# Two-layer token mixer followed by capacity-routed mixture-of-experts blocks

A Trainium2 kernel in Tile, and a series of changes to it. Each change is traced through the code, then its result is given.

The kernel runs two layers, each a mixer with attention, Fourier and pooling branches followed by a block of 16 experts with 96 slots each; layer 0 updates 512 tokens and layer 1 updates 256. Weights arrive as chunks through `Stream`, whose order a dry run records, and the tensor engine multiplies high and low fp16 parts into PSUM. In layer 0 the first 14 experts store their rows in a DRAM tile `ydram`, which indirect DMAs gather per token, while the last two are added through matmuls; layer 1 accumulates all sixteen in PSUM. Tokens beyond a slot count are served by extra rounds in a runtime loop. Pools with tagged slots hold the buffers, and the framework derives the waits from each instruction's reads and writes.

## The inputs

The reference program's inputs, by name, type and shape:

~~~text
x: float32 [1, 256, 1024]
c: float32 [1, 1024]
ctx: float32 [1, 256, 1024]
c_ctx: float32 [1024]
w_ada: float32 [2, 1024, 6144]
b_ada: float32 [2, 6144]
norm1: float32 [2, 1024]
norm2: float32 [2, 1024]
w_in: float32 [2, 1024, 2560]
q_gain: float32 [2, 64]
k_gain: float32 [2, 64]
sink: float32 [2, 8]
pool_w: float32 [2, 4, 128, 128]
pool_scale: float32 [2, 512]
w_branch: float32 [2, 4, 512, 1024]
w_gate: float32 [2, 4, 1024, 1024]
b_gate: float32 [2, 4, 1024]
w_out: float32 [2, 1024, 1024]
router_w: float32 [1024, 16]
router_bias: float32 [16]
w1: float32 [2, 16, 1024, 512]
w3: float32 [2, 16, 1024, 512]
w2: float32 [2, 16, 512, 1024]
norm_f: float32 [1024]
~~~

## The kernel

This version passes the check below. Parts that the changes do not touch are left out, as marked.

~~~python
from contextlib import ExitStack
import numpy as np
import concourse.bass as bass
import concourse.tile as tile
from concourse import mybir
F32 = mybir.dt.float32
F16 = mybir.dt.float16
I32 = mybir.dt.int32
U32 = mybir.dt.uint32
AF = mybir.ActivationFunctionType
ALU = mybir.AluOpType
AX = mybir.AxisListType
PSUM = bass.MemoryType.PSUM
DEPTH = 2
D = 1024
KD = D // 128
T = 256
NTOK = 512
HD = 64
NE = 16
EPG = 4
CAP = 96
SLOTS = EPG * CAP
LATE = 2
EPS = 1e-6
WS = 512.0
AS = 16.0
DS = 1.0 / (WS * AS)
TS = 16.0
GS = 4.0
PSC = 1024.0
ATT_SCALE = HD ** -0.5
POOL_WINDOWS = (2, 4, 8, 16)
BIG = 4096.0
CH = 2048
NSTG = 4
NEXT = (7, 7)
WHOLE = ((15,), (3, 7, 11))
RAW = ("ada", "raw")
NWSP = 3
SPREAD = (1, 2)
NCOL_L = 102
CONST_PARTS = (
    ("ident", 128), ("blk2", 2), ("sel2", 2),
    ("slot", CAP), ("rank0", 4), ("invc", 64),
)
NF = 65
NT = 386
STAGED_PARTS = (("cos", T), ("sin", T), ("dftc", 2 * NF), ("dftt", 2 * NT), ("tri", 128), ("mask01", 128), ("mask10", 128))
# ... lines 50 to 55 left out
CONST_AT, NCONST = offsets(CONST_PARTS)
STAGED_AT, NSTAGED = offsets(STAGED_PARTS)
def shape_constants():
# ... lines 59 to 62 left out
    pos = np.stack([tok // 64, tok % 64])
    freq = 10000.0 ** (-np.arange(0, 32, 2, dtype=np.float64) / 32)
    d = p % 64
    ang = pos[d // 32] * freq[d % 16][:, None]
    c["cos"] = np.cos(ang)
    c["sin"] = np.sin(ang) * np.where(d % 32 < 16, -1.0, 1.0)[:, None]
    c["blk2"] = (p[:, None] // 64 == np.arange(2)).astype(np.float64)
    c["sel2"] = (p[:, None] % 32 == np.arange(2)).astype(np.float64)
    c["tri"] = (p[:, None] < p[None, :]).astype(np.float64)
    c["slot"] = np.tile(np.arange(CAP), (128, 1))
    c["rank0"] = np.tile(3 - np.arange(4), (128, 1))
# ... lines 74 to 77 left out
    ct = np.concatenate([np.cos(b), np.sin(b[:, 1:129]), -np.sin(b[:, 1:129])], 1) * TS
    c["dftt"] = ct.reshape(2, 128, NT).transpose(1, 0, 2).reshape(128, 2 * NT)
    c["mask01"] = np.where(p[None, :] > p[:, None], -60000.0, 0.0)
    c["mask10"] = np.where(p[None, :] < p[:, None], -60000.0, 0.0)
# ... lines 82 to 86 left out
    c["invc"] = np.tile(edge.reshape(1, 64), (128, 1))
    pack = lambda parts: np.ascontiguousarray(np.concatenate([c[n] for n, _ in parts], 1).astype(np.float32))
    return pack(CONST_PARTS), pack(STAGED_PARTS)
SIDE0 = ((0, 2), (0, 4), (0, 3), (1, 1), (1, 0), (1, 2), (1, 4))
SIDE1 = ((1, 3),)
GAP = (2, 2)
BACK = 3
HX = (9, 10)
EV = ((3, 3, 3), (3, 3, 3))
MORE = (1, 1)
LASTING = ("posm", "cw", "cb", "nri", "sp", "se", "ch16")
MLOOK = 2
TURN = 0
class Dry:
    def __getattr__(self, name):
        return self
    def __call__(self, *args, **kwargs):
        return self
    def __getitem__(self, key):
        return self
    def __gt__(self, other):
        return self
    def __enter__(self):
        return self
    def __exit__(self, *args):
        return False
class Pool:
    def __init__(self, pool, bufs):
        self.pool, self.bufs = pool, bufs
    def tile(self, shape, dt, name, tag=None):
        tag = tag or name
        return self.pool.tile(shape, dt, name=name, tag=tag, bufs=self.bufs.get(tag, 1))
def k8(t):
    return t.rearrange("p (k c) -> p k c", k=KD)
def k4(t):
    return t.rearrange("p (k c) -> p k c", k=4)
def chunk_width(spec):
    return 1024 if spec[0] == "half" else 4 * spec[4] if spec[0] in ("rows", "raw", "heads") else CH
def chunk_of(spec, w):
    kind, _, idx, c0 = spec[:4]
    for i in idx:
        w = w[i]
    n = {"half": 128, "cols": 256, "ada": 256, "q": 512}.get(kind) or spec[4]
    w = w[:, c0:c0 + n]
    if kind == "q":
        w = w.reshape(KD, 128, 2, 2, 2, HD)[:, :, :, spec[4]]
        return w.transpose(1, 0, 3, 2, 4).reshape(128, CH)
    if kind == "heads":
        return w.reshape(2, 4, HD, n).transpose(0, 2, 1, 3).reshape(128, 4 * n)
    return w.reshape(-1, 128, n).transpose(1, 0, 2).reshape(128, -1)
class Stream:
    def __init__(self, kn, key, look, ring=None):
# ... lines 139 to 144 left out
    def free(self, j):
        return j < self.cur if self.order[j][0] in RAW else j < self.split
    def fill(self):
        while self.dma < len(self.order):
            j = self.dma
            spec = self.order[j]
            ring, cap, pool = "stage", NSTG, self.kn.stg
            if self.ring:
                ring, cap, pool = "ext", self.kn.next, self.kn.ext
            elif self.kn.ext is not None and spec[0] != "ada" and spec[1] in ("w1", "w2", "w3"):
                n = sum(1 for i in range(j) if self.order[i][1] in ("w1", "w2", "w3"))
                pos = (n - sum(1 for x in HX if x < n)) % (NSTG + self.kn.next + self.kn.spare)
                if n in HX:
                    if not self.kn.h_free:
                        return
                    ring, cap, pool = ("hH", "hL")[HX.index(n)], 1, self.kn.big
                elif pos < self.kn.next:
                    ring, cap, pool = "ext", self.kn.next, self.kn.ext
                elif pos < self.kn.next + self.kn.spare:
                    ring, cap, pool = "X1", 1, self.kn.big
            prev = self.last.setdefault((ring, id(pool)), [])
            if len(prev) >= cap and not self.free(prev[-cap]):
                return
            prev.append(j)
            st = pool.tile([128, CH], F32, name=ring)
            self.load(spec, st)
            self.stage[j] = st
            self.dma += 1
    def load(self, spec, st):
        A, sp = self.kn.A, self.kn.nc.sync
        if self.behind:
# ... lines 176 to 194 left out
    def emit(self, j):
        spec, st = self.order[j], self.stage[j]
        if self.piece == 0:
# ... lines 198 to 202 left out
            self.tiles[j] = tuple(pool.tile([128, CH], F16, name=n) for n in ("whi", "wlo"))
# ... lines 204 to 210 left out
        if done:
            self.piece = 0
            self.split += 1
            self.stage.pop(j)
    def get(self, *spec):
        self.cur += 1
        j = self.cur
        if self.dry:
            self.order.append(spec)
            return Dry() if spec[0] in RAW else (Dry(), Dry())
        assert self.order[j] == spec, (self.order[j], spec)
        self.tiles.pop(j - 1, None)
        while self.split <= j:
            if self.order[self.split][0] in RAW:
                self.split += 1
                continue
            if self.split >= self.dma:
                self.fill()
            self.emit(self.split)
        self.fill()
        assert self.dma > j
        if spec[0] in RAW:
            st = self.stage.pop(j)
            return k8(st) if spec[0] == "ada" else k4(st[:, 0:4 * spec[4]])
        hi, lo = self.tiles[j]
        if spec[0] in ("rows", "heads"):
            n = 4 * spec[4]
            return k4(hi[:, 0:n]), k4(lo[:, 0:n])
        if spec[0] == "half":
            return k8(hi[:, 0:1024]), k8(lo[:, 0:1024])
        return k8(hi), k8(lo)
def run_all(g):
    for _ in g:
        pass
# ... lines 245 to 252 left out
def chain(*gens):
    for g in gens:
        yield from g
class Kernel:
    def __init__(self, tc, A, out, orders, places=None, dry=False):
        self.places = places if places is not None else Dry()
        self.tc, self.A, self.out, self.orders, self.dry = tc, A, out, orders, dry
# ... lines 260 to 273 left out
    def body(self):
        with ExitStack() as ctx:
            self.setup(ctx)
            for l in range(DEPTH):
                self.layer(l)
    def setup(self, ctx):
        tc, nc, A = self.tc, self.nc, self.A
        act, dve, sp = nc.scalar, nc.vector, nc.sync
        def pool(name, space=None, bufs=None, waits=None):
            kw = {} if space is None else {"space": space}
            return Pool(ctx.enter_context(tc.tile_pool(name=name, bufs=1, **kw)), bufs or {})
# ... lines 285 to 292 left out
        self.cst = const.tile([128, NCONST], F32, "cst")
        self.cols = const.tile([128, 16 + DEPTH * NCOL_L], F32, "cols")
# ... lines 295 to 301 left out
        self.ss = const.tile([128, 4, 4], F32, "ss")
        self.rnorm = const.tile([128, 4], F32, "rnorm")
        self.cpad = const.tile([128, 2 * KD + 32], F32, "cpad")
        dve.memset(self.cpad, 0.0)
        act.activation(self.cpad[:, 0:2 * KD].rearrange("p (k r) -> p k r", r=2), self.cols[:, 0:16].rearrange("p (k r) -> p k r", r=2), AF.Silu)
        C = self.C
        for name, src in (("id16", "ident"), ("sel16", "sel2"), ("blk16", "blk2")):
            a, b = CONST_AT[src]
            t = const.tile([128, b - a], F16, name)
            dve.tensor_copy(t, C(src))
            setattr(self, name, t)
        self.bigI = const.tile([128, 128], F16, "bigI")
        dve.tensor_scalar(self.bigI, C("ident"), 32768.0, None, op0=ALU.mult)
        self.mods, self.gcols, self.stat_n = {}, {}, {}
    def load_x(self, queue):
        Xs = [self.big.tile([128, 2, D], F32, f"X{i}") for i in range(2)]
        self.xt = lambda t: Xs[t // 2][:, t % 2]
        for t in range(4):
            src = self.A["x"][0] if t < 2 else self.A["ctx"][0]
            queue.dma_start(self.xt(t), src[(t % 2) * 128:(t % 2 + 1) * 128, :])
    def table_load(self, lo, hi):
        st = self.wk.tile([128, 512], F32, "tabs", tag="t2")
        self.after(self.nc.vector.memset(st[:, 0:1], 0.0))
        self.nc.scalar.dma_start(st[:, 0:hi - lo], self.A["staged"][:, lo:hi])
        return st
# ... lines 327 to 330 left out
    def dft_tables(self, staged, const):
        for name, srcs in (("dftt", staged[0:2]), ("dftc", staged[2:3])):
            a, b = STAGED_AT[name]
            hi = const.tile([128, b - a], F16, name + "h")
            lo = const.tile([128, b - a], F16, name + "l")
# ... lines 336 to 339 left out
    def other_tables(self):
# ... lines 341 to 345 left out
        for n in ("mask01", "mask10", "tri"):
            a, b = STAGED_AT[n]
            m = const.tile([128, 128], F16, n)
# ... lines 349 to 351 left out
        self.ones16 = const.tile([128, 128], F16, "ones16")
        dve.memset(self.ones16, 1.0)
        rwst = self.wk.tile([128, KD, 16], F32, "rwst", tag="t2")
        act.dma_start(rwst, A["router_w"].rearrange("(k p) e -> p k e", p=128))
        self.rw = const.tile([128, KD, 2, 16], F16, "rw")
        self.split(self.rw[:, :, 0, :], self.rw[:, :, 1, :], rwst, WS)
        self.rb = const.tile([128, 16], F32, "rb")
        self.row_load(self.rb, A["router_bias"], 16)
    def C(self, name, lo=0, hi=None):
        a, b = CONST_AT[name]
        return self.cst[:, a + lo:(b if hi is None else a + hi)]
# ... lines 363 to 367 left out
    def after(self, ins):
        if not self.dry:
            self.tc.keep_in_program_order(ins)
    def row_load(self, dst, src, n):
        if self.dry:
            return
        self.nc.scalar.dma_start(dst, bass.AP(tensor=src.tensor, offset=src.offset, ap=[[0, 128], [1, n]]))
    def mm(self, shape=(128, 512), dt=F32, name="mm"):
        return self.ps.tile(list(shape), dt, name)
    def rsqrt(self, dst, v, n):
        dve, sm = self.nc.vector, self.sm
        h = sm.tile([128, n], I32, "rs_h")
        dve.tensor_single_scalar(h, v.bitcast(I32), 1, op=ALU.logical_shift_right)
        y = sm.tile([128, n], F32, "rs_y")
        dve.tensor_scalar(y.bitcast(I32), h, -1.0, 1597463007.0, op0=ALU.mult, op1=ALU.add)
        t = sm.tile([128, n], F32, "rs_t")
# ... lines 384 to 387 left out
    def ada(self, l, which, tick=True):
# ... lines 389 to 391 left out
        raw = const.tile([128, KD, 2] + [2] * gate, F16 if gate else F32, f"ada{which}_{l}")
# ... lines 393 to 397 left out
        def second(c, ph, pl):
# ... lines 399 to 404 left out
            part = self.sm.tile([128, 2, 2], F32, "gpart") if gate else raw[:, c * 2:c * 2 + 2, :]
# ... lines 406 to 418 left out
        for c in range(4):
# ... lines 420 to 429 left out
            ph = self.wk.tile([128, 256], F16, "adah", tag="t2")
            pl = self.wk.tile([128, 256], F16, "adal", tag="t2")
# ... lines 432 to 437 left out
    def gate_rows(self, dst, l, n, r, k0, nk):
        nc = self.nc
        for k in range(k0, k0 + nk, 4):
            m = min(4, k0 + nk - k)
            ps = self.mm()
            for i in range(m):
                for u in range(2):
                    nc.tensor.matmul(ps[:, i * 128:(i + 1) * 128],
                                     self.gcols[l, n][u][:, k + i, r:r + 1].to_broadcast([128, 128]), self.id16,
                                     start=u == 0, stop=u == 1)
            nc.scalar.activation(dst[:, (k - k0) * 128:(k - k0 + m) * 128], ps[:, 0:m * 128], AF.Copy, scale=1.0 / AS)
    def x_stat(self, t, part, lo, n):
        junk = self.wk.tile([128, 512], F32, "junk", tag="t2")
        self.nc.scalar.activation(junk[:, 0:n], self.xt(t)[:, lo:lo + n], AF.Square, accum_out=self.ss[:, t, part:part + 1])
    def rstd(self, r, t0, t1, parts):
        dve, sm = self.nc.vector, self.sm
        v = sm.tile([128, t1 - t0], F32, "ssv")
# ... lines 455 to 457 left out
    def norm_mod(self, *args, **kw):
        run_all(self.norm_steps(*args, **kw))
        return self.h
    def norm_steps(self, l, n, ntok, parts=0, ahead=0):
# ... lines 462 to 464 left out
        hH = self.big.tile([128, KD, NTOK], F16, "hH")
        hL = self.big.tile([128, KD, NTOK], F16, "hL")
# ... lines 467 to 470 left out
        dg = wk.tile([128, 4, 128], F32, "diag", tag="t2")
# ... lines 472 to 482 left out
        for k in range(KD):
# ... lines 484 to 486 left out
            h32 = wk.tile([128, 512], F32, "h32", tag="t2")
# ... lines 488 to 492 left out
            yield
    def mm3(self, ps, wH, wL, xH, xL, nk, first=True, last=True, k0=0):
        pe = self.nc.tensor
        for k in range(k0, nk):
            pe.matmul(ps, wH(k), xH(k), start=first and k == 0, stop=False)
            pe.matmul(ps, wH(k), xL(k), start=False, stop=False)
            pe.matmul(ps, wL(k), xH(k), start=False, stop=last and k == nk - 1)
    def layer(self, l):
# ... lines 501 to 522 left out
        with ExitStack() as scope:
            self.lay = Pool(scope.enter_context(self.tc.tile_pool(name=f"lay{l}", bufs=1)), {})
# ... lines 525 to 527 left out
    def mixer(self, l, nq, side):
        nc, tc, A, W, wk, sm = self.nc, self.tc, self.A, self.W, self.wk, self.sm
        pe, act, dve = nc.tensor, nc.scalar, nc.vector
        C, LC, split, mm3 = self.C, self.LC, self.split, self.mm3
        full = nq == NTOK
        nst = nq // T
        hH, hL = self.h if full else self.norm_mod(l, 1, NTOK, 0, 2)
        scope = ExitStack()
        at = Pool(scope.enter_context(tc.tile_pool(name=f"att{l}", bufs=1)),
                  {"pmH": 3, "pmL": 3, "a2": 3, "P": 3, "pt": 2 - full, "E": 3, "G": 2})
        def feat_part(ps, w, sl, n, k0, k1):
            mm3(ps[:, 0:n], lambda k: w[0][:, k, sl], lambda k: w[1][:, k, sl],
                lambda k: hH[:, k, 0:n], lambda k: hL[:, k, 0:n], k1, k0=k0, last=k1 == KD)
        def feat(ps, w, sl, n, halves=False):
            if halves and n == NTOK:
                feat_part(ps, w, sl, n, 0, 4)
                W.tick()
                yield
                feat_part(ps, w, sl, n, 4, KD)
            else:
# ... lines 548 to 551 left out
        def rope(q32):
            shf = at.tile([128, T], F32, "ropes", tag="a2")
# ... lines 554 to 557 left out
        def project(kind, cq):
            glob = kind == "b"
            if glob:
                turns = at.tile([128, 2, T], F32, "turns")
# ... lines 562 to 567 left out
            P = {}
            if glob:
                gain = sm.tile([128, 2], F32, "gain")
                dve.tensor_scalar(gain[:, 0:1], LC(l, "qg"), AS * DS, None, op0=ALU.mult)
                dve.tensor_scalar(gain[:, 1:2], LC(l, "kg"), AS * DS, None, op0=ALU.mult)
            def squares(ps, n):
                sq = at.tile([128, 512], F32, "sq", tag="a2")
                act.activation(sq[:, 0:n], ps[:, 0:n], AF.Square, scale=4.0 * DS)
                sh = wk.tile([128, 512], F16, "sqh", tag="t2")
                sl = wk.tile([128, 512], F16, "sql", tag="t2")
# ... lines 578 to 583 left out
            def inv_rms(dst, src, n):
                v = sm.tile([128, 32], F32, "qkv")
# ... lines 586 to 590 left out
            k32 = at.tile([128, 512], F32, "k32", tag="G")
# ... lines 592 to 599 left out
            vH = at.tile([128, 4, 128], F16, "vH")
            vL = at.tile([128, 4, 128], F16, "vL")
            split(vH, vL, pv, AS * DS)
            if glob:
                pk = self.mm((128, 4, 2))
                sums(lambda t: pk[:, t, :], sqk, NTOK)
                rsk = sm.tile([128, 4, 2], F32, "rsk")
                inv_rms(rsk.rearrange("p t a -> p (t a)"), pk.rearrange("p t a -> p (t a)"), 8)
                rks = at.tile([128, 4, 2, HD], F32, "rk", tag="G")
                dve.tensor_copy(rks, rsk.unsqueeze(3).to_broadcast([128, 4, 2, HD]))
            else:
                nsink = sm.tile([128, 8], F32, "nsink")
                sink = sm.tile([128, 8], F32, "sink")
# ... lines 613 to 615 left out
            kd = [(at.tile([128, 512], F16, f"kH{a}"), at.tile([128, 512], F16, f"kL{a}")) for a in range(2)]
# ... lines 617 to 628 left out
            qst = at.tile([128, 8, nq], F16, "qs")
            if glob:
                pq = self.ps.tile([128, nq // 128, 4, 2], F32, "pq", tag="pst")
            pend = None
            for j in range(4):
# ... lines 634 to 643 left out
                q32 = at.tile([128, 512], F32, "q32", tag="a2")
# ... lines 645 to 653 left out
            def q_scales():
                sums(lambda t: pq[:, t, 3, :], pend, nq)
                n = nq // 128 * 8
                rs = sm.tile([128, nq // 128, 4, 2], F32, "qkr")
# ... lines 658 to 662 left out
        def attention(P, br, fill):
# ... lines 664 to 666 left out
            def turn():
                if turns:
                    o, i = turns.pop(0)
                    if not self.dry:
                        nc.sync.dma_start_transpose(out=o, in_=i)
            def pair(st, j):
                n = 4 * st + j
                if full:
                    t = self.big.tile([128, CH], F32, "pair", tag=f"X{n % 2}")
                    return t.bitcast(F16).rearrange("p (a c) -> p a c", a=2)
                return at.tile([128, 2, CH], F16, "pt")
            def scores(u):
# ... lines 679 to 682 left out
                mx = sm.tile([128, 2], F32, "mx")
                Ss = []
                for qt in range(2):
                    S = self.ps.tile([128, nk], F32, "S")
# ... lines 687 to 697 left out
                nm = sm.tile([128, 2], F32, "nm")
# ... lines 699 to 704 left out
                E = [at.tile([128, 512], F32, "E") for _ in range(2)]
                ls = sm.tile([128, 2], F32, "ls")
# ... lines 707 to 710 left out
                if not glob:
                    es = sm.tile([128, 2], F32, "es")
# ... lines 713 to 715 left out
                r = sm.tile([128, 2], F32, "rl")
                dve.reciprocal(r, ls)
                p = at.tile([128, 4 * 512], F16, "P")
# ... lines 719 to 727 left out
            def values(st, j):
                nkt = 4 if st == 0 else 2
                kt0 = 4 - nkt
                po = self.ps.tile([128, T], F32, "po", tag="pst")
# ... lines 732 to 739 left out
            scores(units[0])
            next(fill, None)
            for n in range(len(units) + BACK):
                if n + 1 < len(units):
# ... lines 744 to 746 left out
                next(fill, None)
                if TURN == 1:
                    turn()
                next(fill, None)
                if TURN == 2:
                    turn()
                u = units[n - BACK]
                if n >= BACK and u[2] == 1:
                    values(u[0], u[1])
        brs = {}
        def new_br(i):
            brs[i] = (self.big.tile([128, 4, NTOK], F16, f"brH{i}", tag="br"),
                      self.big.tile([128, 4, NTOK], F16, f"brL{i}", tag="br"))
            return brs[i]
        def fourier():
# ... lines 762 to 766 left out
            for n in range(6):
                if n < 4:
# ... lines 769 to 772 left out
                    f[n] = [wk.tile([128, 512], F16, f"f{i}", tag="t2") for i in range(2)]
                    split(f[n][0][:, 0:nq], f[n][1][:, 0:nq], ps[:, 0:nq], AS * DS)
                    yield
                if n >= 2:
                    g = n - 2
                    GH, GL = G.pop(g)
# ... lines 779 to 789 left out
                    o32 = wk.tile([128, 2, T], F32, "dft", tag="t2")
                    B = po[:, 0:nst, 129:256]
# ... lines 792 to 797 left out
                if 1 <= n < 5:
                    fH, fL = f.pop(n - 1)
                    gg = [at.tile([128, 4, 2 * NF], F16, f"G{i}", tag="G") for i in range(2)]
# ... lines 801 to 809 left out
        def pool_weights():
            pwst = wk.tile([128, 4, 128], F32, "pwst", tag="t2")
            act.dma_start(pwst, A["pool_w"][l].rearrange("g c e -> c g e"))
            pooled["w"] = pwH, pwL = [at.tile([128, 4, 128], F16, n) for n in ("pwH", "pwL")]
            split(pwH, pwL, pwst, WS)
            pooled["s"] = psl = sm.tile([128, 4], F32, "psl")
            dve.tensor_scalar(psl, LC(l, "pscale"), AS * DS, None, op0=ALU.mult)
        def pool_group(g):
            w = W.get("half", "w_in", (l,), 512 + g * 128)
            ps = self.mm()
            yield from feat(ps, w, slice(0, 128), nq, True)
            pH = at.tile([128, 512], F16, "pmH")
            pL = at.tile([128, 512], F16, "pmL")
            win = POOL_WINDOWS[g]
            e = win // 2
            for st in range(nst):
                buf = [at.tile([128, T + 16], F32, f"pool{i}") for i in range(2)]
                p0 = at.tile([128, T], F32, "poolp", tag="a2")
                dve.memset(buf[0][:, 0:8], 0.0)
                dve.memset(buf[0][:, T + 8:T + 16], 0.0)
                act.activation(buf[0][:, 8:T + 8], ps[:, st * T:st * T + T], AF.Copy, scale=AS * DS)
                act.activation(p0, ps[:, st * T:st * T + T], AF.Copy, scale=AS * DS)
                cur, hi, lo, d = 1, T + 16, 1, 1
                dve.tensor_tensor(buf[1][:, 1:hi], buf[0][:, 0:hi - 1], buf[0][:, 1:hi], op=ALU.add)
                for _ in range(g):
                    nlo, nhi = lo + d, hi - d
                    dve.tensor_tensor(buf[1 - cur][:, nlo:nhi], buf[cur][:, nlo - d:nhi - d],
                                      buf[cur][:, nlo + d:nhi + d], op=ALU.add)
                    cur, lo, hi, d = 1 - cur, nlo, nhi, d * 2
                sv = buf[cur][:, 8:T + 8]
                dve.tensor_tensor(sv[:, 0:e], sv[:, 0:e], C("invc", 16 * g, 16 * g + e), op=ALU.mult)
                if e > 1:
                    dve.tensor_tensor(sv[:, T - e + 1:T], sv[:, T - e + 1:T],
                                      C("invc", 16 * g + 8, 16 * g + 7 + e), op=ALU.mult)
                dve.scalar_tensor_tensor(p0, sv, 1.0 / win, p0, op0=ALU.mult, op1=ALU.subtract)
                split(pH[:, st * T:st * T + T], pL[:, st * T:st * T + T], p0, 1.0)
                yield
            pooled[g] = pH, pL
        def pool_front():
            pool_weights()
            for g in range(3):
                yield from pool_group(g)
        def pool_back():
            bH, bL = new_br(3)
            pwH, pwL = pooled["w"]
            psl = pooled["s"]
            def mix(g):
                pH, pL = pooled.pop(g)
                po = self.mm()
                mm3(po[:, 0:nq], lambda k: pwH[:, g, :], lambda k: pwL[:, g, :],
                    lambda k: pH[:, 0:nq], lambda k: pL[:, 0:nq], 1)
                act.activation(bH[:, g, 0:nq], po[:, 0:nq], AF.Copy, scale=psl[:, g:g + 1])
                dve.scalar_tensor_tensor(bL[:, g, 0:nq], po[:, 0:nq], psl[:, g:g + 1], bH[:, g, 0:nq],
                                         op0=ALU.mult, op1=ALU.subtract)
            mix(0)
            yield
            last = pool_group(3)
            for g in range(1, 3):
                next(last, None)
                mix(g)
                yield
            yield from last
            mix(3)
            pooled["done"] = True
        mg = self.lay.tile([128, KD, nq], F32, "merged")
        hb = sm.tile([128, 32], F32, "hbg")
        dve.tensor_scalar(hb, LC(l, "bgate"), 0.5, None, op0=ALU.mult)
        def gated(i, first=False):
# ... lines 878 to 885 left out
            for mp in range(4):
                w = W.get("cols", "w_gate", (l, i), mp * 256)
                gts = []
                for u in range(2):
# ... lines 890 to 892 left out
                    gt = wk.tile([128, 512], F32, "gate", tag="t2")
# ... lines 894 to 912 left out
        P = project("b", 1024)
# ... lines 914 to 916 left out
        P = project("c", 1792)
# ... lines 918 to 925 left out
        self.mp = Pool(self.moe_scope.enter_context(tc.tile_pool(name=f"moe{l}", bufs=1)), {"Dg": 1 if full else 2, "ext": NEXT[l], "yHL": 2, "whi": MORE[l], "wlo": MORE[l]})
# ... lines 927 to 930 left out
        mH = [self.big.tile([128, 4, NTOK], F16, f"mH{u}", tag="br") for u in range(2)]
        mL = [self.big.tile([128, 4, NTOK], F16, f"mL{u}", tag="br") for u in range(2)]
# ... lines 933 to 936 left out
        for c in range(4):
# ... lines 938 to 940 left out
            g1 = wk.tile([128, nst, 256], F32, "g1", tag="t2")
            for r in range(nst):
                self.gate_rows(g1[:, r, :], l, 1, r, 2 * c, 2)
            for t in range(nq // 128):
# ... lines 945 to 949 left out
                y = wk.tile([128, 256], F32, "y", tag="t2")
# ... lines 951 to 956 left out
    def moe(self, l, nt, side):
# ... lines 958 to 963 left out
        def h2_tile():
            f = self.lay.tile([128, KD, nt], F32, "merged").rearrange("p k c -> p (k c)").bitcast(F16)
# ... lines 966 to 968 left out
        def turn(k, pin):
            tp = self.ps.tile([128, 2 * ntt, 128], F16, "h2t", tag="pst")
            for n, h in enumerate((hH, hL)):
                for t in range(ntt):
                    pe.transpose(tp[:, n * ntt + t, :], h[:, k, cs(t)], self.id16)
            a = act.copy(h2v[:, :, k, :], tp)
            if pin:
                tc.keep_in_program_order(a)
# ... lines 977 to 986 left out
        def small(name, shape, dt=F32):
            if name in LASTING:
                return sm.tile([128] + shape, dt, name)
            n = int(np.prod(shape))
            if room["at"] + n > 1024:
                room["t"], room["at"] = self.big.tile([128, 1024], F32, "small", tag="br"), 0
# ... lines 993 to 999 left out
        TT = dve.tensor_tensor
# ... lines 1001 to 1012 left out
        h2d = self.dram.tile([128, 2 * ntt * D], F16, "h2d")
# ... lines 1014 to 1067 left out
        def one_hot(g):
            Dg = mp.tile([128, ntt, EPG, CAP], F16, "Dg")
# ... lines 1070 to 1104 left out
        sp_ = small("sp", [2, ntt])
        se_ = small("se", [2, ntt])
        for r in range(2):
            TT(tmp, flat(rk[r]), pos, op=ALU.mult)
            dve.tensor_reduce(sp_[:, r, :], tmp, axis=AX.X, op=ALU.add)
            dve.scalar_tensor_tensor(tmp, flat(rk[r]), float(CAP), C("slot", 0, 16).unsqueeze(1).to_broadcast([128, ntt, 16]),
                                     op0=ALU.mult, op1=ALU.mult)
            dve.tensor_reduce(se_[:, r, :], tmp, axis=AX.X, op=ALU.add)
        pe_all = ntt == 2
        early = 0 if pe_all else NE - LATE
        whole = WHOLE[l]
        if early:
            ydram = self.dram.tile([early * CAP, D], F32, "ydram")
        def experts(W, hot0, h2):
            xg, hot, ys_of, acc = {}, {0: hot0}, {}, {}
            mid = {}
            def dispatch(g):
                if g not in hot:
                    hot[g] = one_hot(g)
                Dg = hot[g]
                if g % 2 == 1:
                    xt = [self.big.tile([128, KD, NTOK], F16, n) for n in ("hH", "hL")]
                    xg[g] = [lambda k, sl, t=t: t[:, k, sl] for t in xt]
                else:
                    xt = [[self.big.tile([128, 4, NTOK], F16, f"xg{u}", tag="br") for u in range(2)] for _ in range(2)]
                    xg[g] = [lambda k, sl, t=t: t[k // 4][:, k % 4, sl] for t in xt]
                for k in range(KD):
                    for n in range(2):
                        ps = self.mm()
                        for t in range(ntt):
                            pe.matmul(ps[:, 0:SLOTS], h2[n][t][:, cs(k)], Dg[:, t].rearrange("p e c -> p (e c)"),
                                      start=t == 0, stop=t == ntt - 1)
                        (dve.tensor_copy if pe_all and g == 0 and n else act.copy)(xg[g][n](k, slice(0, SLOTS)), ps[:, 0:SLOTS])
                    if k % 2 == 1:
                        yield
            def up(e, name):
                g, el = divmod(e, EPG)
                s = slice(el * CAP, (el + 1) * CAP)
                ps = self.mm((128, 4, CAP))
                for c in range(2):
                    w = W.get("cols", name, (l, e), c * 256)
                    for u in range(2):
                        mm3(ps[:, 2 * c + u, :], lambda k: w[0][:, k, cs(u)], lambda k: w[1][:, k, cs(u)],
                            lambda k: xg[g][0](k, s), lambda k: xg[g][1](k, s), KD)
                        W.tick()
                return ps
            def slot_side(e):
# ... lines 1152 to 1155 left out
                sc = sm.tile([CAP, 1], F32, "slotw")
                c2 = sm.tile([CAP, 2], F32, "slotw2")
                dve.tensor_scalar(c2, pc, (1.0 if e in whole else AS * DS) / PSC, None, op0=ALU.mult)
                TT(sc, c2[:, 0:1], c2[:, 1:2], op=ALU.add)
                tp = self.ps.tile([CAP, ntt, 128], F16, "hotT", tag="S" if pe_all else "pst")
                for t in range(ntt):
                    pe.transpose(tp[:, t, :], hot[g][:, t, el, :], self.id16)
                hT = wk.tile([CAP, ntt, 128], F16, "hotT", tag="t2")
                act.copy(hT, tp)
                return sc, hT
            def down(e, hd, between=None):
                if e >= early:
                    sc, hT = slot_side(e)
                    if pe_all:
                        yt = mp.tile([128, 2, D], F16, "yHL")
                    else:
                        yt = mid["y"][e - early]
                    ys_of[e] = hT, yt
                for half in range(2):
                    w = W.get("raw" if e in whole else "rows", "w2", (l, e), half * 512, 512)
                    py = self.ps.tile([CAP, 512], F32, "py", tag="S")
                    if e in whole:
                        for k in range(4):
                            pe.matmul(py, hd[:, k, :], w[:, k, :], start=k == 0, stop=k == 3)
                    else:
                        for k0, k1 in ((0, 2), (2, 4)):
                            mm3(py, lambda k: hd[0][:, k, :], lambda k: hd[1][:, k, :],
                                lambda k: w[0][:, k, :], lambda k: w[1][:, k, :], k1, k0=k0, last=k1 == 4)
                            if between and half and k0 == 0:
                                between()
                    W.tick(2)
                    hs = slice(half * 512, half * 512 + 512)
                    if e >= early:
                        split(yt[0:CAP, 0, hs], yt[0:CAP, 1, hs], py, sc)
                    else:
                        ys = wk.tile([CAP, 512], F32, "ys", tag="t2")
                        act.activation(ys, py, AF.Copy, scale=1.0 / AS if e in whole else DS)
                        act.dma_start(ydram[e * CAP:(e + 1) * CAP, hs], ys)
            def back(ps, e, t, hs, first, last):
                hT, yt = ys_of[e]
                for n in range(2):
                    pe.matmul(ps, hT[:, t, :], yt[0:CAP, n, hs], start=first and n == 0, stop=last and n == 1)
            def add(ps, t, half, yc=None):
                hs = slice(half * 512, half * 512 + 512)
                g2 = mid["g2"][t // 2][:, hs]
                if yc is None:
                    y = wk.tile([128, 512], F32, "yl", tag="t2")
# ... lines 1203 to 1209 left out
            def batch(es, W):
                for ts in ((0, 1), (2, 3)):
                    pb = {}
                    for t in ts:
                        for half in range(2):
                            pb[t, half] = self.mm()
                            for e in es[:-1]:
                                back(pb[t, half], e, t, slice(half * 512, half * 512 + 512), e == es[0], False)
                    for t in ts:
                        y0, y1 = mid["yg", t]
                        for half in range(2):
                            hs = slice(half * 512, half * 512 + 512)
                            ps = pb[t, half]
                            back(ps, es[-1], t, hs, False, t < 2)
                            if t >= 2:
                                pe.matmul(ps, mid["dw"][:, 2 * t - 4, :], y0[:, hs], start=False, stop=False)
                                pe.matmul(ps, mid["dw"][:, 2 * t - 3, :], y1[:, hs], start=False, stop=True)
                            add(ps, t, half, y0 if t < 2 else None)
                        if t >= 2:
                            self.rstd(self.rnorm, (0, 3)[t - 2], t + 1, 2)
                        if t == 0 and W is self.W:
                            self.Wn = Stream(self, l + 1, 2)
                            if not self.dry:
                                self.Wn.behind = True
                                self.Wn.fill()
                                self.Wn.behind = False
            def accumulate(e, halves=(0, 1)):
                for t in range(ntt):
                    for half in halves:
                        back(acc[t, half], e, t, slice(half * 512, half * 512 + 512), e == 0, e == NE - 1)
            def hidden(e, pa, pb):
                sa = wk.tile([128, 4, CAP], F32, "sa", tag="t2")
                act.activation(sa, pa, AF.Silu, scale=DS)
                dve.scalar_tensor_tensor(sa, pb, AS * DS, sa, op0=ALU.mult, op1=ALU.mult)
                if e in whole:
                    return sa
                hd = [wk.tile([128, 4, CAP], F16, f"hd{i}", tag="t2") for i in range(2)]
                split(hd[0], hd[1], sa, 1.0)
                return hd
            def gather(t, idx):
                ygs = []
                for r in range(2):
                    if t >= 2:
                        mid["st"] = mid["st"] if r else self.ext.tile([128, CH], F32, "yg", tag="ext")
                        yg = mid["st"][:, r * D:(r + 1) * D]
                    else:
                        yg = self.big.tile([128, 4, NTOK], F16, "yg", tag="br").rearrange("p k c -> p (k c)").bitcast(F32)
                    if not self.dry:
                        gp.indirect_dma_start(out=yg, out_offset=None, in_=ydram,
                                              in_offset=bass.IndirectOffsetOnAxis(ap=idx[:, r, t:t + 1], axis=0))
                    ygs.append(yg)
                mid["yg", t] = ygs
            def combine(t):
                y0, y1 = mid["yg", t]
                tc.keep_in_program_order(act.activation(y0, y0, AF.Copy, scale=wr[:, 0, t:t + 1]))
                dve.scalar_tensor_tensor(y0, y1, wr[:, 1, t:t + 1], y0, op0=ALU.mult, op1=ALU.add)
            def index():
                ixf = sm.tile([128, 2, ntt], F32, "ixf")
                dve.tensor_scalar(inr, sp_, 0.0, None, op0=ALU.is_ge)
                dve.scalar_tensor_tensor(inr, sp_, float(CAP), inr, op0=ALU.is_lt, op1=ALU.mult)
                dve.scalar_tensor_tensor(inr, se_, float(early * CAP), inr, op0=ALU.is_lt, op1=ALU.mult)
                TT(wr, cw, inr, op=ALU.mult)
                TT(ixf, sp_, se_, op=ALU.add)
                TT(ixf, ixf, inr, op=ALU.mult)
                dve.tensor_copy(idx, ixf)
            def side_rows():
                m = self.lay.tile([128, KD, nt], F32, "merged").rearrange("p k c -> p (k c)")
                if early:
                    y = m[:, 0:2 * D].bitcast(F16).rearrange("p (i n c) -> p i n c", i=2, n=2)
                    mid["y"] = [y[:, 0], y[:, 1]]
                at = 2 if early else 0
                mid["g2"] = [m[:, (at + r) * D:(at + r + 1) * D] for r in range(nt // T)]
                for r in range(nt // T):
                    self.gate_rows(mid["g2"][r], l, 2, r, 0, KD)
            if not pe_all:
                inr = sm.tile([128, 2, ntt], F32, "inr")
                wr = sm.tile([128, 2, ntt], F32, "wr")
                idx = sm.tile([128, 2, ntt], U32, "idx")
            else:
                for t in range(ntt):
                    for half in range(2):
                        acc[t, half] = self.ps.tile([128, 512], F32, f"acc{t}{half}", tag=("mm", "pst")[half])
            run_all(dispatch(0))
            prev = more = None
            for e in range(NE):
                pa = up(e, "w1")
                if more:
                    next(more, None)
                    next(more, None)
                if prev is not None:
                    down(e - 1, prev)
                if e == NE - 1 and early:
                    late = sm.tile([128, 2, ntt], U32, "late")
                    tc.keep_in_program_order(dve.tensor_copy(late, idx))
                    for t in range(ntt):
                        gather(t, late)
                    dw = mid["dw"] = wk.tile([128, 4, 128], F32, "dw", tag="t2")
                    for t in range(2, 4):
                        for r in range(2):
                            dve.tensor_scalar(dw[:, 2 * t - 4 + r, :], C("ident"), wr[:, r, t:t + 1], AS,
                                              op0=ALU.mult, op1=ALU.mult)
                pb = up(e, "w3")
                if e == NE - 1 and pe_all:
                    nf = self.ext.tile([128, CH], F32, "nf", tag="ext")[:, 0:D]
                    self.row_load(nf, A["norm_f"], D)
                if more:
                    run_all(more)
                    more = None
                if pe_all and e:
                    accumulate(e - 1)
                prev = hidden(e, pa, pb)
                if early and e == 1:
                    index()
                if e % EPG == 1 and e // EPG < 3:
                    more = dispatch(e // EPG + 1)
                if e == 10:
                    side_rows()
            if pe_all:
                o = self.big.tile([128, KD, NTOK], F16, "hH").rearrange("p k c -> p (k c)").bitcast(F32)
                def first_half():
                    accumulate(NE - 1, (0,))
                    for t in range(ntt):
                        add(acc[t, 0], t, 0)
                down(NE - 1, prev, first_half)
                accumulate(NE - 1, (1,))
                for t in range(ntt):
                    add(acc[t, 1], t, 1)
                    self.rstd(self.rnorm, t, t + 1, 2)
                    for half in range(2):
                        hs = slice(half * 512, half * 512 + 512)
                        ot = o[:, t * D + half * 512:t * D + half * 512 + 512]
                        dve.scalar_tensor_tensor(ot, xt(t)[:, hs], self.rnorm[:, t:t + 1], nf[:, hs], op0=ALU.mult, op1=ALU.mult)
                        (act, sp)[half].dma_start(self.out[0, t * 128:(t + 1) * 128, hs], ot)
            else:
                combine(0)
                down(NE - 1, prev)
                combine(1)
                batch((NE - 2, NE - 1), W)
        experts(self.W, first_hot, h2)
        nrv = nc.values_load(nri[0:1, 0:1], min_val=0, max_val=nmax)
        with tc.If(nrv > 0):
            with tc.For_i(0, nrv, 1):
                dve.tensor_scalar(posm, posm, -float(CAP), None, op0=ALU.add)
                dve.tensor_scalar(sp_, sp_, -float(CAP), None, op0=ALU.add)
                W = Stream(self, 10 + l, 1, "ext")
                if not self.dry:
                    W.fill()
                h2f, h2 = h2_tile()
                sp.dma_start(h2f[:, 0:2 * ntt * D], h2d)
                experts(W, one_hot(0), h2)
        self.ext = None
        self.h_free = False
        self.moe_scope.close()
_RAW = ["x", "ctx", "sink", "pool_w", "router_w", "router_bias", "norm_f"]
def host_arrays(inputs, orders):
# ... lines 1365 to 1367 left out
    for l in range(DEPTH):
        parts += [col(inputs["b_ada"][l]), col(inputs["norm1"][l]), col(inputs["norm2"][l]),
                  col(inputs["b_gate"][l].reshape(-1)), col(inputs["pool_scale"][l]),
                  np.tile(inputs["q_gain"][l], 2)[:, None], np.tile(inputs["k_gain"][l], 2)[:, None]]
# ... lines 1372 to 1378 left out
    for specs in orders.values():
        for spec in specs:
            if spec[1:] not in places:
                at = chunks.setdefault(spec[1], [])
                places[spec[1:]] = len(at)
                at.append(chunk_of(spec, w_branch if spec[1] == "w_branch" else np.asarray(inputs[spec[1]])))
    for name, at in chunks.items():
        arr[name] = np.stack([np.pad(c, ((0, 0), (0, max(x.shape[1] for x in at) - c.shape[1]))) for c in at])
    return arr, places
def build(inputs):
    import concourse.bacc as _bacc
    nc = _bacc.Bacc("TRN2", target_bir_lowering=False, num_devices=1)
    orders = {}
    Kernel(Dry(), Dry(), Dry(), orders, dry=True).body()
    arrays, A = {}, {}
    arr, places = host_arrays(inputs, orders)
    for name, a in arr.items():
        arrays[f"in_{name}_dram"] = a
        A[name] = nc.dram_tensor(f"in_{name}_dram", a.shape, mybir.dt.from_np(a.dtype), kind="ExternalInput").ap()
    out = nc.dram_tensor("out_0_dram", (1, T, D), F32, kind="ExternalOutput").ap()
    with tile.TileContext(nc) as tc:
        Kernel(tc, A, out, orders, places).body()
    return nc, arrays
# ... lines 1402 to 1407 left out
~~~

## The check

Each version is built for the chip and then run in the instruction-level simulator with its race detector on. The run must end, and the outputs must be finite and agree with the reference within bounds. A version can fail by a data race (a PSUM bank conflict among them), a semaphore race, a deadlock, NaN or inf, wrong values, a read of memory that it has not written, or a refusal by the build. The simulator fills memory that was never written with NaN and refuses most reads of bytes that still belong to an earlier tile. Tile gives a tile its slot at its first write; tiles of one tag take their slots in the order in which the code first writes them, while other ready work may be reordered; a deadlock over slots is found when the kernel is built.

## Change 1, to the kernel above

~~~diff
--- before.py
+++ after.py
@@ -35,7 +35,7 @@
 CH = 2048
 NSTG = 4
 NEXT = (7, 7)
-WHOLE = ((15,), (3, 7, 11))
+WHOLE = ((15,), (15,))
 RAW = ("ada", "raw")
 NWSP = 3
 SPREAD = (1, 2)
@@ -104,7 +104,7 @@
         return self
     def __getitem__(self, key):
         return self
-    def __gt__(self, other):
+    def __lt__(self, other):
         return self
     def __enter__(self):
         return self
@@ -1111,10 +1111,9 @@
                                      op0=ALU.mult, op1=ALU.mult)
             dve.tensor_reduce(se_[:, r, :], tmp, axis=AX.X, op=ALU.add)
         pe_all = ntt == 2
-        early = 0 if pe_all else NE - LATE
+        early = NE - LATE
         whole = WHOLE[l]
-        if early:
-            ydram = self.dram.tile([early * CAP, D], F32, "ydram")
+        ydram = self.dram.tile([early * CAP, D], F32, "ydram")
         def experts(W, hot0, h2):
             xg, hot, ys_of, acc = {}, {0: hot0}, {}, {}
             mid = {}
@@ -1177,6 +1176,8 @@
                     if e in whole:
                         for k in range(4):
                             pe.matmul(py, hd[:, k, :], w[:, k, :], start=k == 0, stop=k == 3)
+                            if between and half and k == 1:
+                                between()
                     else:
                         for k0, k1 in ((0, 2), (2, 4)):
                             mm3(py, lambda k: hd[0][:, k, :], lambda k: hd[1][:, k, :],
@@ -1236,7 +1237,7 @@
             def accumulate(e, halves=(0, 1)):
                 for t in range(ntt):
                     for half in halves:
-                        back(acc[t, half], e, t, slice(half * 512, half * 512 + 512), e == 0, e == NE - 1)
+                        back(acc[t, half], e, t, slice(half * 512, half * 512 + 512), e == early, e == NE - 1)
             def hidden(e, pa, pb):
                 sa = wk.tile([128, 4, CAP], F32, "sa", tag="t2")
                 act.activation(sa, pa, AF.Silu, scale=DS)
@@ -1259,10 +1260,13 @@
                                               in_offset=bass.IndirectOffsetOnAxis(ap=idx[:, r, t:t + 1], axis=0))
                     ygs.append(yg)
                 mid["yg", t] = ygs
-            def combine(t):
+            def combine(t, gated=False):
                 y0, y1 = mid["yg", t]
                 tc.keep_in_program_order(act.activation(y0, y0, AF.Copy, scale=wr[:, 0, t:t + 1]))
                 dve.scalar_tensor_tensor(y0, y1, wr[:, 1, t:t + 1], y0, op0=ALU.mult, op1=ALU.add)
+                if gated:
+                    TT(y0, y0, mid["g2"][t // 2], op=ALU.mult)
+                    TT(xt(t), xt(t), y0, op=ALU.add)
             def index():
                 ixf = sm.tile([128, 2, ntt], F32, "ixf")
                 dve.tensor_scalar(inr, sp_, 0.0, None, op0=ALU.is_ge)
@@ -1274,35 +1278,36 @@
                 dve.tensor_copy(idx, ixf)
             def side_rows():
                 m = self.lay.tile([128, KD, nt], F32, "merged").rearrange("p k c -> p (k c)")
-                if early:
+                if not pe_all:
                     y = m[:, 0:2 * D].bitcast(F16).rearrange("p (i n c) -> p i n c", i=2, n=2)
                     mid["y"] = [y[:, 0], y[:, 1]]
-                at = 2 if early else 0
+                at = 0 if pe_all else 2
                 mid["g2"] = [m[:, (at + r) * D:(at + r + 1) * D] for r in range(nt // T)]
                 for r in range(nt // T):
                     self.gate_rows(mid["g2"][r], l, 2, r, 0, KD)
-            if not pe_all:
-                inr = sm.tile([128, 2, ntt], F32, "inr")
-                wr = sm.tile([128, 2, ntt], F32, "wr")
-                idx = sm.tile([128, 2, ntt], U32, "idx")
-            else:
+            inr = sm.tile([128, 2, ntt], F32, "inr")
+            wr = sm.tile([128, 2, ntt], F32, "wr")
+            idx = sm.tile([128, 2, ntt], U32, "idx")
+            def fetch():
+                late = sm.tile([128, 2, ntt], U32, "late")
+                tc.keep_in_program_order(dve.tensor_copy(late, idx))
                 for t in range(ntt):
-                    for half in range(2):
-                        acc[t, half] = self.ps.tile([128, 512], F32, f"acc{t}{half}", tag=("mm", "pst")[half])
+                    gather(t, late)
             run_all(dispatch(0))
             prev = more = None
             for e in range(NE):
                 pa = up(e, "w1")
+                if e == NE - 1 and pe_all:
+                    combine(0, True)
                 if more:
                     next(more, None)
                     next(more, None)
                 if prev is not None:
                     down(e - 1, prev)
-                if e == NE - 1 and early:
-                    late = sm.tile([128, 2, ntt], U32, "late")
-                    tc.keep_in_program_order(dve.tensor_copy(late, idx))
-                    for t in range(ntt):
-                        gather(t, late)
+                if e == NE - 1 and pe_all:
+                    combine(1, True)
+                if e == NE - 1 and not pe_all:
+                    fetch()
                     dw = mid["dw"] = wk.tile([128, 4, 128], F32, "dw", tag="t2")
                     for t in range(2, 4):
                         for r in range(2):
@@ -1315,15 +1320,20 @@
                 if more:
                     run_all(more)
                     more = None
-                if pe_all and e:
+                if pe_all and e > early:
+                    for t in range(ntt):
+                        for half in range(2):
+                            acc[t, half] = self.ps.tile([128, 512], F32, f"acc{t}{half}", tag=("mm", "pst")[half])
                     accumulate(e - 1)
                 prev = hidden(e, pa, pb)
-                if early and e == 1:
+                if e == 1:
                     index()
                 if e % EPG == 1 and e // EPG < 3:
                     more = dispatch(e // EPG + 1)
                 if e == 10:
                     side_rows()
+                if e == early and pe_all:
+                    fetch()
             if pe_all:
                 o = self.big.tile([128, KD, NTOK], F16, "hH").rearrange("p k c -> p (k c)").bitcast(F32)
                 def first_half():
@@ -1346,8 +1356,11 @@
                 combine(1)
                 batch((NE - 2, NE - 1), W)
         experts(self.W, first_hot, h2)
+        tc.mark_branch_hint_location(f"more{l}", "LikelyTaken", engines=mybir.ALL_ENGINES)
         nrv = nc.values_load(nri[0:1, 0:1], min_val=0, max_val=nmax)
-        with tc.If(nrv > 0):
+        with tc.If(nrv < 1, preferred_fallthrough_block=False, label=f"more{l}") as more_rounds:
+            pass
+        with more_rounds.Else():
             with tc.For_i(0, nrv, 1):
                 dve.tensor_scalar(posm, posm, -float(CAP), None, op0=ALU.add)
                 dve.tensor_scalar(sp_, sp_, -float(CAP), None, op0=ALU.add)
~~~

Layer 1 now stores its first fourteen experts' rows in `ydram` and gathers them back, accumulating only the last two in PSUM, with expert 15 whole in both layers and the extra rounds in an `Else` block. Two things are to be checked: whether `fetch()` gathers only stored rows into `yg` tiles that find free `br` slots, and whether `first_half()` runs inside `down()` after its `yt` half is written.

In layer 1 `fetch()` is emitted at the end of turn e = 14, after that turn's `down(e - 1, prev)`. By then the stores of both halves of all 96 rows of experts 0 to 13, 1344 rows, have been emitted. `index()` sets `idx` to 0 unless `sp_` lies in [0, 96) and `se_` is below 1344, so `late` names only rows 0 to 1343. The gathers read the tile those stores wrote and wait for them.

The fetch asks for 2 × 2 = 4 `yg` tiles of tag `br`. `dispatch(2)` took four such slots for `xg`, last read in `up(11, "w3")`, and group 3 lives in `hH` and `hL`. Four slots are free.

For expert 15 `between()` stands in the whole branch at half 1, k = 1, after half 0's `split(yt[0:CAP, 0, hs], yt[0:CAP, 1, hs], py, sc)`. `accumulate(NE - 1, (0,))` reads only columns 0 to 511. `py` and `acc` occupy separate 2 KiB banks, and the Trainium skill's page "PSUM — Partial Sum Buffer" lets a matmul change accumulation bits only in the bank that it writes, so `py` continues intact at k = 2.

Verdict: it passes the check.

Result: the version passed the check.

## Change 2, on top of change 1

~~~diff
--- before.py
+++ after.py
@@ -104,7 +104,7 @@
         return self
     def __getitem__(self, key):
         return self
-    def __lt__(self, other):
+    def __gt__(self, other):
         return self
     def __enter__(self):
         return self
@@ -1296,16 +1296,17 @@
             run_all(dispatch(0))
             prev = more = None
             for e in range(NE):
+                if e == NE - 1 and pe_all:
+                    fetch()
                 pa = up(e, "w1")
-                if e == NE - 1 and pe_all:
-                    combine(0, True)
                 if more:
                     next(more, None)
                     next(more, None)
                 if prev is not None:
                     down(e - 1, prev)
                 if e == NE - 1 and pe_all:
-                    combine(1, True)
+                    for t in range(ntt):
+                        combine(t, True)
                 if e == NE - 1 and not pe_all:
                     fetch()
                     dw = mid["dw"] = wk.tile([128, 4, 128], F32, "dw", tag="t2")
@@ -1332,8 +1333,6 @@
                     more = dispatch(e // EPG + 1)
                 if e == 10:
                     side_rows()
-                if e == early and pe_all:
-                    fetch()
             if pe_all:
                 o = self.big.tile([128, KD, NTOK], F16, "hH").rearrange("p k c -> p (k c)").bitcast(F32)
                 def first_half():
@@ -1356,11 +1355,8 @@
                 combine(1)
                 batch((NE - 2, NE - 1), W)
         experts(self.W, first_hot, h2)
-        tc.mark_branch_hint_location(f"more{l}", "LikelyTaken", engines=mybir.ALL_ENGINES)
         nrv = nc.values_load(nri[0:1, 0:1], min_val=0, max_val=nmax)
-        with tc.If(nrv < 1, preferred_fallthrough_block=False, label=f"more{l}") as more_rounds:
-            pass
-        with more_rounds.Else():
+        with tc.If(nrv > 0):
             with tc.For_i(0, nrv, 1):
                 dve.tensor_scalar(posm, posm, -float(CAP), None, op0=ALU.add)
                 dve.tensor_scalar(sp_, sp_, -float(CAP), None, op0=ALU.add)
~~~

For layer 1 this moves `fetch()` to the start of the last expert's turn, runs both `combine()` calls after `down(e - 1, prev)`, and restores the plain `tc.If(nrv > 0)`. Two things are to be checked: whether every `ydram` row that `late` names is stored before `fetch()` gathers it, and whether `xt(t)` receives both the `combine()` and `add()` terms before `self.rstd` is used.

`fetch()` now opens turn e = 15, and turn e = 14 has already emitted `down(13, prev)`. `down()` stores to `ydram` only for e below `early` = 14, two halves of 96 rows each, so all 1344 rows precede the gathers. `down(14)`, emitted after them, writes `yt` and touches no `ydram` row. `index()` keeps `late` within 0 to 1343, with 0 for masked entries, and the gathers wait on the stores through the tracked read of `ydram`.

Both `combine(t, True)` calls follow `down(14)` and end in `TT(xt(t), xt(t), y0, op=ALU.add)` over all 1024 columns. `accumulate(14)` then opens the four `acc` tiles, with the start flag from `e == early`.

After the loop, expert 15 is in `whole`, so `between()` fires once, at half 1 and k = 1: `accumulate(NE - 1, (0,))` closes `acc[t, 0]` and `add(acc[t, 0], t, 0)` follows. The tail does the same for half 1, and only then calls `self.rstd(self.rnorm, t, t + 1, 2)`. Each row has both terms before its scale is taken.

Verdict: it passes the check.

Result: the version passed the check.

## Change 3, on top of change 1

~~~diff
--- before.py
+++ after.py
@@ -34,7 +34,7 @@
 BIG = 4096.0
 CH = 2048
 NSTG = 4
-NEXT = (7, 7)
+NEXT = (8, 8)
 WHOLE = ((15,), (15,))
 RAW = ("ada", "raw")
 NWSP = 3
@@ -534,7 +534,7 @@
         hH, hL = self.h if full else self.norm_mod(l, 1, NTOK, 0, 2)
         scope = ExitStack()
         at = Pool(scope.enter_context(tc.tile_pool(name=f"att{l}", bufs=1)),
-                  {"pmH": 3, "pmL": 3, "a2": 3, "P": 3, "pt": 2 - full, "E": 3, "G": 2})
+                  {"pmH": 4, "pmL": 4, "a2": 3, "P": 3, "pt": 2 - full, "E": 3, "G": 2})
         def feat_part(ps, w, sl, n, k0, k1):
             mm3(ps[:, 0:n], lambda k: w[0][:, k, sl], lambda k: w[1][:, k, sl],
                 lambda k: hH[:, k, 0:n], lambda k: hL[:, k, 0:n], k1, k0=k0, last=k1 == KD)
@@ -847,7 +847,7 @@
             pooled[g] = pH, pL
         def pool_front():
             pool_weights()
-            for g in range(3):
+            for g in range(4):
                 yield from pool_group(g)
         def pool_back():
             bH, bL = new_br(3)
@@ -861,15 +861,9 @@
                 act.activation(bH[:, g, 0:nq], po[:, 0:nq], AF.Copy, scale=psl[:, g:g + 1])
                 dve.scalar_tensor_tensor(bL[:, g, 0:nq], po[:, 0:nq], psl[:, g:g + 1], bH[:, g, 0:nq],
                                          op0=ALU.mult, op1=ALU.subtract)
-            mix(0)
-            yield
-            last = pool_group(3)
-            for g in range(1, 3):
-                next(last, None)
+            for g in range(4):
                 mix(g)
                 yield
-            yield from last
-            mix(3)
             pooled["done"] = True
         mg = self.lay.tile([128, KD, nq], F32, "merged")
         hb = sm.tile([128, 32], F32, "hbg")
@@ -1297,15 +1291,13 @@
             prev = more = None
             for e in range(NE):
                 pa = up(e, "w1")
-                if e == NE - 1 and pe_all:
-                    combine(0, True)
                 if more:
                     next(more, None)
                     next(more, None)
                 if prev is not None:
                     down(e - 1, prev)
                 if e == NE - 1 and pe_all:
-                    combine(1, True)
+                    combine(0, True)
                 if e == NE - 1 and not pe_all:
                     fetch()
                     dw = mid["dw"] = wk.tile([128, 4, 128], F32, "dw", tag="t2")
@@ -1326,6 +1318,8 @@
                             acc[t, half] = self.ps.tile([128, 512], F32, f"acc{t}{half}", tag=("mm", "pst")[half])
                     accumulate(e - 1)
                 prev = hidden(e, pa, pb)
+                if e == NE - 1 and pe_all:
+                    combine(1, True)
                 if e == 1:
                     index()
                 if e % EPG == 1 and e // EPG < 3:
@@ -1400,7 +1394,7 @@
     return arr, places
 def build(inputs):
     import concourse.bacc as _bacc
-    nc = _bacc.Bacc("TRN2", target_bir_lowering=False, num_devices=1)
+    nc = _bacc.Bacc("TRN2", target_bir_lowering=False, num_devices=1, dynamic_dma_scratch_size=4096)
     orders = {}
     Kernel(Dry(), Dry(), Dry(), orders, dry=True).body()
     arrays, A = {}, {}
~~~

All four pooling groups move into `pool_front()`, with deeper `pmH`, `pmL` and `ext` buffers, a smaller DMA scratch, and later `combine()` calls in layer 1. Two things are to be checked: whether a `dynamic_dma_scratch_size` of 4096 holds the descriptors that the `gather()` calls need, and whether all four `pmH`/`pmL` pairs are written and held in SBUF until `mix()` reads them.

Each `gather()` index moves one `ydram` row of 1024 × 4 = 4096 contiguous bytes, so a gather of 128 rows needs 128 data descriptors and 16 completion descriptors per side, 144 in each ring. The Trainium skill's page "DMA: Bandwidth & Descriptors" gives a descriptor 16 bytes and each ring 16 partitions. Taking the 4096 as bytes per partition, like the 16 KiB carveout, a ring holds 65,536 / 16 = 4096 descriptors. In one round layer 0 issues 8 gathers, 1152 descriptors per ring, and layer 1 issues 4, 576. Both fit.

The smaller scratch frees 12 KiB per partition of the 16 KiB carveout. One more `ext` tile takes 8 KiB and one more `pmH` and `pmL` take 1 KiB each, 10 KiB together.

`pool_group(g)` writes `nst` pieces of T columns, which is all `nq` columns, and sets `pooled[g]` only after the last. `mix(g)` pops that entry, so its matmuls are emitted behind the complete pair and wait on its writers. Four pairs have four slots per tag, so no later group takes a slot before `mix()` has read it.

Verdict: it passes the check.

Result: the version passed the check.

## Change 4, on top of change 2

~~~diff
--- before.py
+++ after.py
@@ -1176,8 +1176,6 @@
                     if e in whole:
                         for k in range(4):
                             pe.matmul(py, hd[:, k, :], w[:, k, :], start=k == 0, stop=k == 3)
-                            if between and half and k == 1:
-                                between()
                     else:
                         for k0, k1 in ((0, 2), (2, 4)):
                             mm3(py, lambda k: hd[0][:, k, :], lambda k: hd[1][:, k, :],
@@ -1333,6 +1331,8 @@
                     more = dispatch(e // EPG + 1)
                 if e == 10:
                     side_rows()
+                if e == early and pe_all:
+                    fetch()
             if pe_all:
                 o = self.big.tile([128, KD, NTOK], F16, "hH").rearrange("p k c -> p (k c)").bitcast(F32)
                 def first_half():
~~~

This removes the `between()` call from the whole-expert branch of `down()` and adds a second `fetch()` for layer 1 at the end of expert 14's turn. Two things are to be checked: whether `first_half()` still runs for expert 15, so that `acc[t, 0]` is finished and added to `xt(t)`, and whether the `yg` tiles of both `fetch()` calls find free `br` slots.

`WHOLE[1]` is `(15,)`, so `down(NE - 1, prev, first_half)` takes the branch `if e in whole:`. That branch now holds only the four matmuls into `py`; the call `between()` remains solely in the `else` branch. `first_half()` is therefore never called for expert 15.

`accumulate(14)` opened all four `acc` tiles, but the tail runs only `accumulate(NE - 1, (1,))` and `add(acc[t, 1], t, 1)`. `acc[0, 0]` and `acc[1, 0]` hold expert 14 alone, never receive expert 15, and no one reads them. `xt(t)[:, 0:512]` gets the `combine()` term of experts 0 to 13 and nothing from the last two.

The first `fetch()` fills four `yg` tiles that have no reader, because the second replaces `mid["yg", t]` before `combine()`. They are released when their gathers end, and tag `br` has at least the four slots that `dispatch(2)` used, so the second set is placed and read. The slots hold. Columns 0 to 511 of the output are built from rows without the contributions of experts 14 and 15.

Verdict: it gives wrong values.

Result: the version gave wrong values.

~~~text
output 0 (1, 256, 1024): relative error 1.639e-01 (under 2e-2 is asked for); farthest at (0, 13, 372): -1.781996488571167 for 0.0025315280072391033
~~~
